# A change to a kernel

A Trainium2 kernel in raw Bass. Each change is traced through the code before it is run; then its result is given, and at the end why.

## The inputs

From the reference program:

~~~python
D_MODEL = 1024
BATCH = 1
SEQ = 256
DEPTH = 1
DEC_BATCH = 8
DEC_SEQ = 1
PAST_LEN = 2048
PAGE_SIZE = 128
GDN_HEADS = 4
GDN_DK = 128
GDN_DV = 128
CONV_WIDTH = 4
GDN_CHUNK = 64
MLA_HEADS = 4
MLA_NOPE = 128
MLA_ROPE = 64
MLA_V = 128
MLA_Q_RANK = 384
MLA_KV_RANK = 256
ROPE_THETA = 10000.0
Q_BLOCK = 128
MLA_SCALE = (MLA_NOPE + MLA_ROPE) ** -0.5
MEM_TOKENS = 256
X_HEADS = 4
X_HEAD_DIM = D_MODEL // X_HEADS
N_EXPERTS = 32
TOP_K = 4
D_FF = D_MODEL
SWIGLU_LIMIT = 7.0
SWIGLU_ALPHA = 1.702
NORM_EPS = 1e-6
GDN_QK_W = GDN_HEADS * GDN_DK
GDN_V_W = GDN_HEADS * GDN_DV
CONV_CH = 2 * GDN_QK_W + GDN_V_W
MLA_OUT_W = MLA_HEADS * MLA_V
MIX_WIDTH = GDN_V_W + MLA_OUT_W
IN_SPLITS = (CONV_CH, GDN_V_W, GDN_HEADS, GDN_HEADS, MLA_Q_RANK, MLA_KV_RANK, MLA_ROPE)
IN_COLS = CONV_CH + GDN_V_W + 2 * GDN_HEADS + MLA_Q_RANK + MLA_KV_RANK + MLA_ROPE
kernel_name = 'hybrid_gdn_mla_xmem_moe_step'
~~~

The reference program's inputs, by name, type and shape:

~~~text
x_prompt: float32 [1, 256, 1024]
x_sample: float32 [8, 1, 1024]
state_gdn: float32 [1, 8, 4, 128, 128]
state_conv: float32 [1, 8, 3, 1536]
cache_latent: float32 [160, 1, 128, 256]
cache_krope: float32 [160, 1, 128, 64]
page_table: int32 [8, 16]
cache_mem_k: float32 [1, 8, 256, 4, 256]
cache_mem_v: float32 [1, 8, 256, 4, 256]
mem_prompt: float32 [1, 256, 1024]
norm_mix: float32 [1, 1024]
w_in: float32 [1, 1024, 2760]
conv_w: float32 [1, 4, 1536]
a_log: float32 [1, 4]
dt_bias: float32 [1, 4]
gdn_norm: float32 [1, 128]
q_norm: float32 [1, 384]
w_uq: float32 [1, 384, 4, 192]
kv_norm: float32 [1, 256]
w_uk: float32 [1, 256, 4, 128]
w_uv: float32 [1, 256, 4, 128]
w_out: float32 [1, 1024, 1024]
norm_x: float32 [1, 1024]
mem_norm: float32 [1, 1024]
w_xq: float32 [1, 1024, 1024]
w_xk: float32 [1, 1024, 1024]
w_xv: float32 [1, 1024, 1024]
w_xo: float32 [1, 1024, 1024]
norm_ffn: float32 [1, 1024]
w_router: float32 [1, 1024, 32]
b_router: float32 [1, 32]
w_e1: float32 [1, 32, 1024, 2048]
b_e1: float32 [1, 32, 2048]
w_e2: float32 [1, 32, 1024, 1024]
b_e2: float32 [1, 32, 1024]
norm_final: float32 [1024]
~~~

## The kernel

This version passes the check below. Parts that the changes do not touch are left out, as marked.

~~~python
import numpy as np
import concourse.bass as bass
from concourse import mybir
F32 = mybir.dt.float32
BF16 = mybir.dt.bfloat16
I32 = mybir.dt.int32
ALU = mybir.AluOpType
ACT = mybir.ActivationFunctionType
AX = mybir.AxisListType.X
P = 128
D = 1024
KD = D // P
SEQ, DEC = 256, 8
TOK = SEQ + DEC
NT = 3
ROWS = (P, P, DEC)
H = 4
CHUNK = 64
CONV = 1536
CB = CONV // P
# ... lines 21 to 30 left out
MEM = 256
# ... lines 32 to 36 left out
C_ID, C_ONE, C_TRI, C_BLK, C_LVL = 0, 128, 256, 384, 512
# ... lines 38 to 51 left out
V_CONV, V_MIX, V_MEM, V_X, V_FFN, V_Q, V_GDN, V_ALL = 0, 48, 56, 64, 72, 80, 83, 84
# ... lines 53 to 83 left out
        self.sem, self.n = sem, 0
    def link(self, eng, ins):
        self.n += 1
        ins.then_inc(self.sem, 1)
        eng.wait_ge(self.sem, self.n)
class Arena:
    def __init__(self, tensor, at):
        self.tensor, self.at = tensor, at
    def take(self, shape, dt=F32):
        n = int(np.prod(shape[1:])) * (2 if dt is BF16 else 4) // 4
        ap = self.tensor[0:shape[0], self.at:self.at + n]
        self.at += n
        assert self.at <= self.tensor.shape[1], self.at
        if dt is not F32:
            ap = ap.bitcast(dt)
        if len(shape) > 2:
            names = "abcd"[:len(shape) - 1]
            ap = ap.rearrange(f"p ({' '.join(names)}) -> p {' '.join(names)}", **{k: n for k, n in zip(names, shape[1:])})
        return ap
def rep(ap, shape):
    return ap.unsqueeze(len(ap.shape)).broadcast_to(shape)
def rep1(ap, shape):
    return ap.unsqueeze(1).broadcast_to(shape)
def cols(t):
    return slice(t * P, t * P + ROWS[t])
def build(nc, x_prompt, x_sample, state_gdn, state_conv, cache_latent, cache_krope, page_table,
# ... lines 110 to 115 left out
    def sem(name, lasting=False):
        s = nc.alloc_semaphore(name)
        if not lasting:
            recent.append(s)
        return s
# ... lines 121 to 127 left out
    vec = keep("vec", [P, V_ALL])
    res = keep("res", [P, NT, D])
    xnT = keep("xnT", [P, KD, TOK])
    arena = keep("arena", [P, ARENA])
    small = keep("small", [P, 64])
    ps = nc.alloc_psum_tensor("ps", [P, 8, 512], F32)
    def c_(at, n=P, rows=P):
        return cst[0:rows, at:at + n]
    ident = c_(C_ID)
    dve_chain, act_chain, pool_chain = (Chain(sem(n, True)) for n in ("dve_steps", "act_steps", "pool_steps"))
    stored = sem("outputs_stored", True)
    n_stored = [0]
    def store(eng, dst, src):
# ... lines 141 to 146 stand in the diff
    x_factors, row_made, row_moved = sem("input_factors"), sem("factor_row_made"), sem("factor_row_moved")
    w_in_loaded = [sem(f"w_in{k}_loaded") for k in range(KD)]
# ... lines 149 to 151 left out
    def norm_steps(tag, src, tiles, gain_at, ready, ready_at, at, dst=None, kept=None, banks=range(8)):
        squared, varied, rooted, scaled = (sem(f"{tag}_{n}") for n in ("squared", "varied", "rooted", "scaled"))
        turned, emptied = sem(f"{tag}_turned"), sem(f"{tag}_emptied")
# ... lines 155 to 159 left out
        def squares(act):
            act.wait_ge(ready, ready_at)
            for t in tiles:
                act_chain.link(act, nc.scalar.activation(junk[0:ROWS[t], :], src[0:ROWS[t], t, :], ACT.Square,
                                                        accum_out=small[0:ROWS[t], t:t + 1]))
            nc.scalar.copy(small[:, 3:4], small[:, 3:4]).then_inc(squared, 1)
            act.wait_ge(varied, 1)
            nc.scalar.activation(small[:, 4:4 + n], small[:, 4:4 + n], ACT.Sqrt).then_inc(rooted, 1)
# ... lines 168 to 172 left out
        def scale(dve, i):
            t, place = tiles[i], i % 2 if kept is None else i
            if i >= 2 and kept is None:
                dve.wait_ge(turned, 2 * (i - 1))
            nc.vector.tensor_scalar(xs[0:ROWS[t], place, :], src[0:ROWS[t], t, :], small[0:ROWS[t], 8 + t:9 + t], None, ALU.mult).then_inc(scaled, 1)
        def turn(pe, i):
            r, place = ROWS[tiles[i]], i % 2 if kept is None else i
            pe.wait_ge(scaled, i + 1)
            for j in range(2):
# ... lines 182 to 186 left out
                last.then_inc(turned, 1)
        def take_out(dve, i):
            r = ROWS[tiles[i]]
            for j in range(2):
                dve.wait_ge(turned, 2 * i + j + 1)
                nc.vector.tensor_tensor(dst[:, 4 * j:4 * j + 4, cols(tiles[i])],
                                        ps[:, banks[(2 * i + j) % nb], :].rearrange("p (k n) -> p k n", k=4)[:, :, 0:r],
                                        rep(vec[:, gain_at + 4 * j:gain_at + 4 * j + 4], [P, 4, r]), ALU.mult).then_inc(emptied, 1)
        return squares, factors, scale, turn, take_out, emptied
    def normed_transposed(tag, src, tiles, *rest_of, **named):
        squares, factors, scale, turn, take_out, _ = norm_steps(tag, src, tiles, *rest_of, **named)
# ... lines 198 to 214 left out
    qkv = heads.take([P, CB, TOK])
# ... lines 216 to 222 left out
    AT_SIG = heads.at
    sig = heads.take([P, CB, TOK])
# ... lines 225 to 230 stand in the diff
    st = keepers.take([P, DEC * H, P])
    otok = keepers.take([P, NT, H, P])
    S = keepers.take([P, H, P])
    gsb = keepers.take([P, 104])
    eg = keepers.take([P, 104])
    gw = keepers.take([P, 8, NT * H])
# ... lines 237 to 275 left out
    rk = keepers.take([P, NT, 2 * H])
# ... lines 277 to 297 left out
    qk_ready, v_ready = sem("conv_qk_ready"), sem("conv_v_ready")
# ... lines 299 to 311 left out
    ap = {n: sem("att_" + n) for n in ("scored", "max", "exp", "probs", "turned", "pt_ready", "out")}
# ... lines 313 to 325 left out
    for _ in range(2):
# ... lines 327 to 334 left out
    def load_sequence(pool, b):
        for slots, rows in ((lat_slots, lat_rows), (kr_slots, kr_rows)):
            pool.indirect_dma_start(slots[b % NSLOT].rearrange("p i n -> p (i n)"), None, rows,
# ... lines 338 to 340 left out
    G_CUM, G_TOT, G_CH, G_SMP, G_BSMP, G_LEFT = 0, 8, 16, 32, 64, 96
    slots = Arena(arena, AT_SLOTS)
# ... lines 343 to 351 stand in the diff
    g1 = {n: sem("gdn_" + n) for n in (
        "squared", "summed", "added", "rooted", "inverted", "neg_abs", "exp", "plus1", "ln", "gates", "sums", "sums_read",
        "exp_sums", "rows_exp", "rows_made", "rows_off", "row_min", "dec_exp", "betas", "betas_read", "turned", "turned_read",
        "products")}
    with nc.Block() as block:
        @block.sync
        def _(sp):
# ... lines 359 to 383 left out
            sp.wait_ge(stored, n_stored[0])
# ... lines 385 to 387 left out
            pool.wait_ge(rest_proj, 7)
            load_sequence(pool, 0)
# ... lines 390 to 397 stand in the diff
                    for k in range(4):
                        last = pe.transpose(ps[:, 2 * t + j, k * P:(k + 1) * P], res[:, t, (4 * j + k) * P:(4 * j + k + 1) * P], ident)
                    last.then_inc(x_turned, 1)
# ... lines 401 to 403 left out
            last.then_inc(x_turned, 1)
            pe.wait_ge(x_moved, 5)
            for k in range(KD):
                pe.wait_ge(w_in_loaded[k], 16)
                for c in range(FIRST):
                    last = pe.matmul(ps[:, c, 0:TOK], win[:, k, c * P:(c + 1) * P], xnT[:, k, :],
# ... lines 410 to 415 stand in the diff
                    for t in range(NT):
                        r = ROWS[t]
                        last = pe.matmul(ps[:, 7, cols(t)], small[0:r, 8 + t:9 + t].broadcast_to([r, P]), c_(C_ID, r, r), start=True, stop=True)
# ... lines 419 to 541 left out
            for h in range(H):
# ... lines 543 to 549 left out
                last.then_inc(ap["scored"], 1)
# ... lines 551 to 570 left out
            for h in range(H):
                pe.wait_ge(ap["probs"], h + 1)
                if h == 2:
# ... lines 574 to 576 left out
                    pe.matmul(ps[0:DEC, 3, 0:DEC * H], krT[:, SEQ:TOK], qrp[:, 0, :, 0:H], start=False, stop=True).then_inc(ml["snew"], 1)
# ... lines 578 to 581 left out
                last.then_inc(ap["turned"], 1)
            for h in range(H):
                pe.wait_ge(ap["pt_ready"], h + 1)
# ... lines 585 to 587 left out
                pe.matmul(ps[:, bank, P:SEQ], vtok[:, 1, h * P:(h + 1) * P], pT[:, h, SEQ:384], start=False, stop=True).then_inc(ap["out"], 1)
        @block.vector
        def _(dve):
            link = lambda ins: dve_chain.link(dve, ins)
            link(nc.vector.memset(small[:, :], 0.0))
# ... lines 593 to 601 stand in the diff
                    nc.vector.tensor_tensor(xnT[:, 4 * j:4 * j + 4, cols(t)], ps[:, 2 * t + j, :].rearrange("p (k n) -> p k n", k=4),
                                            rep(vec[:, V_MIX + 4 * j:V_MIX + 4 * j + 4], [P, 4, P]), ALU.mult).then_inc(x_moved, 1)
            dve.wait_ge(x_turned, 5)
            nc.vector.tensor_tensor(xnT[:, :, SEQ:TOK], ps[:, 4, 0:KD * DEC].rearrange("p (k n) -> p k n", k=KD),
                                    rep(vec[:, V_MIX:V_MIX + KD], [P, KD, DEC]), ALU.mult).then_inc(x_moved, 1)
            dve.wait_ge(x_rooted, 1)
            nc.vector.reciprocal(small[:, 8:8 + NT], small[:, 4:4 + NT]).then_inc(x_factors, 1)
# ... lines 609 to 614 stand in the diff
            dve.wait_ge(hist_turned, 1)
            nc.vector.tensor_copy(cs[:, :, :, 0:3], ps[:, 7, 0:CB * 24].rearrange("p (c b j) -> p c b j", c=CB, j=3)).then_inc(hist_moved, 1)
            for c in range(CB):
                dve.wait_ge(conv_proj, c + 1)
                nc.vector.tensor_tensor(cs[:, c, :, 3], ps[:, c % FIRST, SEQ:TOK], row[:, SEQ:TOK], ALU.mult)
# ... lines 620 to 641 left out
            nc.vector.tensor_tensor(qkv[:, 0:2 * H, :], qkv[:, 0:2 * H, :], sig[:, 0:2 * H, :], ALU.mult).then_inc(qk_ready, 1)
            nc.vector.tensor_tensor(qkv[:, 2 * H:CB, :], qkv[:, 2 * H:CB, :], sig[:, 2 * H:CB, :], ALU.mult).then_inc(v_ready, 1)
            dve.wait_ge(v_ready, 1)
# ... lines 645 to 740 left out
            for t in range(2):
                dve.wait_ge(g1["betas"], t + 1)
                nc.vector.tensor_tensor(LT[:, t], decT[:, t], ps[:, (6, 3)[t], :].rearrange("p (h n) -> p h n", h=H), ALU.mult).then_inc(g1["betas_read"], 1)
            for t in range(2):
                dve.wait_ge(g1["turned"], t + 1)
# ... lines 746 to 748 left out
                nc.vector.tensor_tensor(vb[:, t], vt, rep(gw[:, 7, 4 * t:4 * t + 4], [P, H, P]), ALU.mult).then_inc(g1["turned_read"], 1)
# ... lines 750 to 752 left out
            def negative_max(h):
                dve.wait_ge(ap["scored"], h + 1)
                for a in (0, SEQ):
                    nc.vector.tensor_tensor(sc[:, h, a:a + P], ps[:, SC_BANKS[h], a:a + P], c_(C_CAUS), ALU.add)
                link(nc.vector.tensor_copy(sc[:, h, P:SEQ], ps[:, SC_BANKS[h], P:SEQ]))
                m = mx[:, 2 * h:2 * h + 2]
                nc.vector.tensor_reduce(m[:, 0:1], sc[:, h, 0:P], AX, ALU.max)
                link(nc.vector.tensor_reduce(m[:, 1:2], sc[:, h, P:384], AX, ALU.max))
                nc.vector.tensor_scalar(m, m, -MLA_SCALE, None, ALU.mult).then_inc(ap["max"], 1)
            def scaled(h):
                dve.wait_ge(ap["exp"], h + 1)
# ... lines 764 to 766 left out
                nc.vector.tensor_scalar(sc[:, h, P:384], sc[:, h, P:384], total[:, 1:2], None, ALU.mult).then_inc(ap["probs"], 1)
# ... lines 768 to 777 left out
            nc.vector.tensor_tensor(snew, ps[0:DEC, 3, 0:DEC * H].rearrange("p (b h) -> p b h", b=DEC), rep(c_(C_ID, DEC, DEC), [DEC, DEC, H]), ALU.mult).then_inc(ml["snew_read"], 1)
# ... lines 779 to 789 stand in the diff
            act.dma_start(vrow[V_CONV:V_MIX, :], conv_w[0].rearrange("j (c p) -> (j c) p", p=P)).then_inc(vec_loaded, 16)
# ... lines 791 to 816 left out
            nc.scalar.activation(sig, qkv[:, :, :], ACT.Sigmoid).then_inc(sig_done, 1)
# ... lines 818 to 820 left out
            nc.scalar.activation(sq[:, :, :], qkv[:, 0:2 * H, :], ACT.Square).then_inc(g1["squared"], 1)
# ... lines 822 to 828 left out
            nc.scalar.activation(rk, rk, ACT.Sqrt).then_inc(g1["rooted"], 1)
# ... lines 830 to 833 left out
            nc.scalar.activation(gw[:, 2, :], gw[:, 1, :], ACT.Exp).then_inc(g1["exp"], 1)
# ... lines 835 to 860 left out
            def exps(h):
                act.wait_ge(ap["max"], h + 1)
                for i, (a, b) in enumerate(((0, P), (P, 384))):
                    n = 2 * h + i
                    last = nc.scalar.activation(sc[:, h, a:b], sc[:, h, a:b], ACT.Exp, bias=mx[:, n:n + 1], scale=MLA_SCALE,
                                                accum_out=small[:, 38 + n:39 + n])
                last.then_inc(ap["exp"], 1)
# ... lines 868 to 884 left out
    def sampled_pe(pe, k):
# ... lines 886 to 899 left out
        def score():
            sb, sm_ = (k - 1) // 4, (k - 1) % 4
            pe.wait_ge(sa["even_moved"], 2 * k)
            pe.wait_ge(sa["odd_moved"], 2 * k)
            if sm_ == 0 and sb > 0:
                pe.wait_ge(sa["exp"], sb)
            for j in range(3):
                for i in range(4):
                    keys = KT[:, (k - 1) % 2, i // 2, :]
                    a = (0, P, 2 * P)[j] if i % 2 == 0 else (3 * P, 4 * P, 2 * P)[j]
                    lhs = qlp[:, j, sb, :] if j < 2 else qrp[:, i % 2, sb, :]
                    last = pe.matmul(ps[32 * i:32 * i + 32, 7, sm_ * P:(sm_ + 1) * P], lhs, keys[:, a:a + P],
                                     start=(j == 0), stop=(j == 2), tile_position=(0, 32 * i))
            last.then_inc(sa["scored"], 1)
# ... lines 914 to 937 left out
    def sampled_dve(dve, k):
# ... lines 939 to 943 left out
        for p in range(2 if b < DEC else 0):
            dve.wait_ge(sa["odd_turned"], 2 * k + p + 1)
            if k >= 2:
                dve.wait_ge(sa["scored"], k - 1)
# ... lines 948 to 951 left out
    def sampled_act(act, k):
        b, m = k // 4, k % 4
        def even(p):
            act.wait_ge(sa["even_turned"], 2 * k + p + 1)
            if k >= 2:
                act.wait_ge(sa["scored"], k - 1)
# ... lines 958 to 960 left out
        if b > 0 and m == 1:
# ... lines 962 to 964 left out
            nc.scalar.activation(Pb[:, :], ps[:, 7, :], ACT.Exp, bias=nmax[:, b - 1:b], scale=MLA_SCALE,
                                 accum_out=lsum[:, b - 1:b]).then_inc(sa["exp"], 1)
# ... lines 967 to 988 left out
        return range(k, k + PER_HEAD)
# ... lines 990 to 1007 stand in the diff
                nc.vector.tensor_copy(X[:, t], ps[:, 2 + t, :].rearrange("p (h n) -> p h n", h=H)).then_inc(x_ready, 1)
            for m in range(1, LEVELS):
                if m + 1 < LEVELS:
                    for t in range(2):
                        dve.wait_ge(y_made, 2 * (m - 1) + t + 1)
                        nc.vector.tensor_tensor(CT[:, t], LT[:, t], level(m + 1), ALU.mult).then_inc(c_ready, 1)
                for k in level_steps(m, False):
                    sampled_dve(dve, k)
                for t in range(2):
                    dve.wait_ge(z_made, 2 * (m - 1) + t + 1)
                    if m + 1 < LEVELS:
                        nc.vector.tensor_tensor(X[:, t], X[:, t], ps[:, t, :].rearrange("p (h n) -> p h n", h=H), ALU.subtract)
# ... lines 1020 to 1025 stand in the diff
                nc.vector.tensor_copy(wT[:, t], ps[:, 2 + t, :].rearrange("p (h n) -> p h n", h=H))
        @block.scalar
# ... lines 1028 to 1044 left out
            for k in range(STEP_SCAN):
                sampled_pool(pool, k)
# ... lines 1047 to 1053 stand in the diff
            for m in range(1, LEVELS):
                for t in range(2):
                    if m > 1:
                        pe.wait_ge(c_ready, 2 * (m - 2) + t + 1)
                    pe.wait_ge(x_ready, 2 * (m - 1) + t + 1)
# ... lines 1059 to 1072 left out
            for t in range(2):
                pe.wait_ge(x_ready, 2 * (LEVELS - 1) + t + 1)
                for h in range(H):
                    pe.matmul(ps[:, t, h * P:(h + 1) * P], XT[:, t, h, :], vb[:, t, h, :], start=True, stop=True)
# ... lines 1077 to 1083 stand in the diff
            for k in range(STEP_SCAN, STEP_HEAD):
                sampled_act(act, k)
# ... lines 1086 to 1090 left out
        def _(dve):
            for i in range(NC):
                t, r = i // 2, CHUNK * (i % 2)
                rows = slice(r, r + CHUNK)
                if i == 0:
                    nc.vector.tensor_copy(vnew[rows, t], u[rows, t]).then_inc(v_ready, 1)
                else:
                    dve.wait_ge(seen, i)
                    nc.vector.tensor_tensor(vnew[rows, t], u[rows, t], ps[rows, 0, :].rearrange("p (h n) -> p h n", h=H), ALU.subtract).then_inc(v_ready, 1)
                for k in chunk_steps(i, 0):
                    sampled_dve(dve, k)
                dve.wait_ge(add_made, i + 1)
                for h in range(H):
                    made = ps[:, 1, h * P:(h + 1) * P]
                    a = G_CH + 2 * (4 * t + h) + i % 2
                    if i == 0:
                        last = nc.vector.tensor_copy(S[:, h, :], made)
                    else:
                        last = nc.vector.scalar_tensor_tensor(S[:, h, :], S[:, h, :], eg[:, a:a + 1], made, ALU.mult, ALU.add)
# ... lines 1110 to 1121 stand in the diff
                t, r = i // 2, CHUNK * (i % 2)
                rows = slice(r, r + CHUNK)
                if i > 0:
                    pe.wait_ge(s_ready, i)
# ... lines 1126 to 1146 stand in the diff
    wk, wv, wout, wxq, wxo = (weight(at) for at in (AT_WK, AT_WV, AT_WOUT, AT_WXQ, AT_WXO))
    memt = Arena(arena, AT_MEMT).take([P, 2, D])
    mem_loaded, wk_loaded, wv_loaded, wout_loaded, wxq_loaded, wxo_loaded = (
        sem(n, True) for n in ("mem_loaded", "wk_loaded", "wv_loaded", "wout_loaded", "wxq_loaded", "wxo_loaded"))
    def load_w_out(sp, half):
        k = slice(4 * half, 4 * half + 4)
        sp.dma_start(wout[:, k], w_out[0, 512 * half:512 * (half + 1)].rearrange("(k p) n -> p k n", p=P)).then_inc(wout_loaded, 16)
    gn = {n: sem("gnorm_" + n) for n in ("sig", "var", "root", "ready", "turned")}
# ... lines 1155 to 1161 stand in the diff
            for half in range(2):
                load_w_out(sp, half)
            store(sp, gdn_prompt[0, 0].rearrange("h k v -> k h v"), S[:, :, :])
# ... lines 1165 to 1167 left out
            sp.wait_ge(sm["updated"], H)
            store(sp, gdn_sample[0].rearrange("b h k v -> k (b h) v"), st[:, :, :])
        @block.scalar
        def _(act):
            sampled_act(act, STEP_HEAD)
            act.wait_ge(sm["seen"], 1)
# ... lines 1174 to 1183 left out
            for k in range(STEP_HEAD, STEPS):
                sampled_pool(pool, k)
# ... lines 1186 to 1196 stand in the diff
            dve.wait_ge(sm["seen"], 1)
            s_k, s_q, k_t, v_t = ps[:, 0, 0:P], ps[:, 0, P:2 * P], ps[:, 1, 0:P], ps[:, 1, P:2 * P]
# ... lines 1199 to 1208 left out
            last.then_inc(sm["read"], 1)
            sampled_dve(dve, STEP_HEAD + 1)
            z = rest[:, :, Z0:Z0 + H * P]
            for h in range(H):
                if h == 1:
                    dve.wait_ge(sm["read"], 1)
# ... lines 1215 to 1221 left out
                dve.wait_ge(sm["outer"], h + 1)
# ... lines 1223 to 1226 left out
                last.then_inc(sm["updated"], 1)
                for k in head_steps(h):
                    sampled_dve(dve, k)
                if h == 2:
                    dve.wait_ge(gn["root"], 1)
                    link(nc.vector.reciprocal(gw[:, 1, :], gw[:, 1, :]))
                    nc.vector.tensor_tensor(o3, o3, rep(gw[:, 1, :], [P, NT * H, P]), ALU.mult).then_inc(gn["ready"], 1)
            for t in range(NT):
                dve.wait_ge(gn["turned"], t + 1)
                nc.vector.tensor_scalar(yT[:, 0:H, cols(t)], ps[:, t, :].rearrange("p (h n) -> p h n", h=H)[:, :, 0:ROWS[t]],
# ... lines 1237 to 1243 stand in the diff
            for h in range(H):
                pe.matmul(ps[32 * h:32 * h + DEC, 0, 2 * P:2 * P + 1], qk[:, h, :], c_(C_ONE, 1), start=True, stop=True, tile_position=(0, 32 * h))
            pe.wait_ge(state_loaded, 16)
            for padded, a in ((kz, 0), (qz, P)):
# ... lines 1248 to 1251 left out
            last.then_inc(sm["seen"], 1)
            sampled_pe(pe, STEP_HEAD)
            sampled_pe(pe, STEP_HEAD + 1)
            pe.wait_ge(sm["read"], 1)
            for h in range(H):
                if h >= 2:
                    pe.wait_ge(sm["updated"], h - 1)
                rows = slice(32 * h, 32 * h + DEC)
                for j in range(2):
                    last = pe.matmul(ps[:, 2 * (h % 2) + j, :], krow[rows, :], delta[rows, 4 * j:4 * j + 4, :], start=True, stop=True, tile_position=(32 * h, 0))
                last.then_inc(sm["outer"], 1)
# ... lines 1263 to 1265 left out
            for t in range(NT):
                pe.wait_ge(sm["updated"], 3 if t < 2 else 4)
# ... lines 1268 to 1270 left out
                last.then_inc(gn["turned"], 1)
    clear_semaphores()
    jn = {n: sem("join_" + n) for n in ("turned", "max", "exp", "coef", "coef_turned", "ready", "summed", "out_ready", "out", "y")}
# ... lines 1274 to 1282 left out
    def join_products(pe, stage):
        if stage == 0:
            pe.transpose(ps[0:DEC, 7, 0:P], lmax, ident)
            pe.transpose(ps[0:DEC, 7, P:2 * P], lsum, ident).then_inc(jn["turned"], 1)
# ... lines 1287 to 1308 left out
        nc.scalar.activation(part, part, ACT.Exp, scale=MLA_SCALE)
        nc.scalar.activation(own, own, ACT.Exp, scale=MLA_SCALE).then_inc(jn["exp"], 1)
    def join_weights(dve):
        link = lambda ins: dve_chain.link(dve, ins)
# ... lines 1313 to 1381 left out
    def load_cross_weights(sp):
# ... lines 1383 to 1386 left out
        sp.dma_start(wv, w_xv[0].rearrange("(k p) n -> p k n", p=P)).then_inc(wv_loaded, 16)
        sp.wait_ge(stored, states_stored)
        sp.dma_start(wxq, w_xq[0].rearrange("(k p) n -> p k n", p=P)).then_inc(wxq_loaded, 16)
    memT = Arena(arena, AT_WXO).take([P, KD, MEM])
    squares, factors, scale, turn, take_out, _ = norm_steps("mem", memt, (0, 1), V_MEM, mem_loaded, 16, AT_WXO + KD * MEM, dst=memT, banks=(5, 6))
# ... lines 1392 to 1414 left out
    mk = Arena(arena, AT_QX).take([P, 2, D])
    mkT = Arena(arena, AT_MKT).take([P, KD, MEM])
    mv = Arena(arena, AT_MV).take([P, 2, D])
    qxT = Arena(arena, AT_QX).take([P, KD, TOK])
    oxT = xnT
    G = 4
    Kx = Arena(arena, AT_WK).take([P, G, 2, D])
    Vx = Arena(arena, AT_WV).take([P, G, 2, D])
# ... lines 1423 to 1429 stand in the diff
    full = [sem(f"ring{s}_full", True) for s in range(RING)]
    free = [sem(f"ring{s}_free", True) for s in range(RING)]
    FILLS = 24
    def fill(sp, n, e):
# ... lines 1434 to 1438 left out
        else:
            k = 2 * ((n - 16) // 2)
            src = w_e2[0, bass.ds(e + x, 1), k * P:(k + 2) * P, :].rearrange("a (k p) n -> p (a k) n", p=P)
            sp.dma_start(ring[s].rearrange("p (k n) -> p k n", k=2), src).then_inc(full[s], 16)
    after_wxq = Arena(arena, AT_WXQ)
    scx = after_wxq.take([P, 8, MEM])
# ... lines 1445 to 1459 stand in the diff
            store(sp, memv_prompt[0, 0].rearrange("(t p) h n -> p t (h n)", p=P), mv)
# ... lines 1461 to 1463 left out
        def _(pe):
            def memory_part(i):
                t, n = PARTS[i]
                w = wk if i < 4 else wv
# ... lines 1468 to 1473 stand in the diff
                    for s in range(2):
# ... lines 1475 to 1494 stand in the diff
                            for t in range(2):
# ... lines 1496 to 1538 stand in the diff
            def part_out(i):
                t, n = PARTS[i]
                dve.wait_ge(kv_made, i + 1)
                nc.vector.tensor_copy((mk if i < 4 else mv)[:, t, n * 512:(n + 1) * 512], ps[:, i % 4, :]).then_inc(kv_moved, 1)
            def negative_max(h):
                dve.wait_ge(cx["scored"], h + 1)
                m = small[:, 30 + 2 * h:32 + 2 * h]
                link(nc.vector.tensor_reduce(m, ps[:, 4 + h, :].rearrange("p (q n) -> p q n", q=2), AX, ALU.max))
                nc.vector.tensor_scalar(m, m, -X_SCALE, None, ALU.mult).then_inc(cx["max"], 1)
            def probs_out(h):
                dve.wait_ge(cx["turned"], h + 1)
# ... lines 1550 to 1556 stand in the diff
                if i < NT:
                    take_out(dve, i)
# ... lines 1559 to 1583 stand in the diff
                                          "pt_ready", "out", "o_moved_act", "o_moved_dve", "o_turned", "o_done")}
    XPARTS = 3
    MAXR = -(-TOK // SLOTS)
# ... lines 1587 to 1615 left out
    after_wxq = Arena(arena, AT_WXQ)
# ... lines 1617 to 1664 left out
    with nc.Block() as block:
# ... lines 1666 to 1714 left out
        def _(pe):
# ... lines 1716 to 1794 left out
            def score(n):
                pe.wait_ge(sx["moved_act"], 2 * n + 2)
                pe.wait_ge(sx["moved_dve"], 2 * n + 2)
                for j in range(2):
                    for h in range(H):
                        last = pe.matmul(ps[32 * h:32 * h + 32, 4, 0:MEM], qpad[:, 2 * h + j, n, :], KTx[:, n % 2, 2 * h + j, :],
                                         start=(n == 0 and j == 0), stop=(n == DEC - 1 and j == 1), tile_position=(0, 32 * h))
                last.then_inc(sx["scored"], 1)
# ... lines 1803 to 1958 left out
        def _(act):
# ... lines 1960 to 1969 left out
            def squares(t, half=None):
                a, b = (0, D) if half is None else (512 * half, 512 * (half + 1))
                at = 3 if half == 0 else t
                return nc.scalar.activation(junk[t][0:ROWS[t], a:b], res[0:ROWS[t], t, a:b], ACT.Square, accum_out=stat[0:ROWS[t], at:at + 1])
# ... lines 1974 to 2060 left out
            def squares(t, a, b, at):
                act_chain.link(act, nc.scalar.activation(glu[0:ROWS[t], a:b], res[0:ROWS[t], t, a:b], ACT.Square, accum_out=small[0:ROWS[t], at:at + 1]))
# ... lines 2063 to 2169 left out
            nc.vector.tensor_scalar(pS[:, :], pS[:, :], small[:, 48:49], None, ALU.mult).then_inc(sx["probs"], 1)
# ... lines 2171 to 2173 left out
            nc.vector.tensor_copy(pST.rearrange("p s b h -> p s h b"), ps[:, 5, 0:2 * P].rearrange("p (s h b) -> p s h b", s=2, h=H)[:, :, :, 0:16]).then_inc(sx["pt_ready"], 1)
# ... lines 2175 to 2363 left out
~~~

## The check

Each version is built for the chip and then run in the instruction-level simulator with its race detector on. The run must end, and the outputs must be finite and agree with the reference within bounds. A version can fail by a data race, a semaphore race, a deadlock, NaN or inf, wrong values, a read of memory that it has not written, or a refusal by the build. The simulator fills memory that was never written with NaN and refuses most reads of bytes that still belong to an earlier tile.

## Change 1, to the kernel above

~~~diff
--- before.py
+++ after.py
@@ -141,6 +141,7 @@
         n_stored[0] += 16
         eng.dma_start(dst, src).then_inc(stored, 16)
     const_loaded, ident_loaded, x_loaded, vec_loaded = sem("const_loaded"), sem("ident_loaded"), sem("x_loaded", True), sem("vec_loaded")
+    gain_loaded, gain_turned = sem("gain_loaded"), sem("gain_turned")
     vec_turned, vec_moved, small_cleared = sem("vec_turned"), sem("vec_moved"), sem("small_cleared")
     tile_loaded = [sem(f"x_tile{t}_loaded") for t in range(NT)]
     x_turned, x_moved, x_rooted = sem("input_turned"), sem("input_moved"), sem("input_rooted")
@@ -225,6 +226,7 @@
     row = heads.take([P, TOK])
     junk_x = Arena(arena, AT_SIG).take([P, D])
     vrow = Arena(arena, AT_SIG + D).take([V_ALL, P])
+    gain_row = Arena(arena, AT_SIG + D + P).take([KD, P])
     yT = xnT
     AT_SLOTS = 2 * CACHED
     keepers = Arena(arena, AT_STATES)
@@ -343,9 +345,11 @@
     decT, X, CT, qTe, iT, kd, LT, kbe, vb, XT = (slots.take([P, 2, H, P]) for _ in range(10))
     Y, u, vnew, wT = decT, decT, X, CT
     for_sample = Arena(arena, AT_SLOTS)
-    kz, qz = (for_sample.take([P, H, DEC, DEC]) for _ in range(2))
-    qk = for_sample.take([P, H, DEC])
+    kz, qz = (keepers.take([P, H, DEC, DEC]) for _ in range(2))
+    qk = keepers.take([P, H, DEC])
     delta = for_sample.take([P, DEC, P])
+    def level(m):
+        return rep1(c_(C_LVL + m * P), [P, H, P])
     g, beta = gw[:, 6, :].rearrange("p (t h) -> p t h", h=H), gw[:, 7, :].rearrange("p (t h) -> p t h", h=H)
     state_loaded = sem("state_loaded", True)
     decay_loaded = sem("decay_loaded")
@@ -390,8 +394,8 @@
         @block.tensor
         def _(pe):
             pe.wait_ge(ident_loaded, 16)
-            pe.wait_ge(vec_loaded, 7 * 16)
-            pe.transpose(ps[:, 7, 0:V_ALL], vrow[:, :], c_(C_ID, V_ALL, V_ALL)).then_inc(vec_turned, 1)
+            pe.wait_ge(gain_loaded, 16)
+            pe.transpose(ps[:, 5, 0:KD], gain_row[:, :], c_(C_ID, KD, KD)).then_inc(gain_turned, 1)
             for t in range(2):
                 pe.wait_ge(tile_loaded[t], 16)
                 for j in range(2):
@@ -410,6 +414,9 @@
                                      start=(k == 0), stop=(k == KD - 1))
                     if k == KD - 1:
                         last.then_inc(conv_proj, 1)
+                if k == 1:
+                    pe.wait_ge(vec_loaded, 7 * 16)
+                    pe.transpose(ps[:, 7, 0:V_ALL], vrow[:, :], c_(C_ID, V_ALL, V_ALL)).then_inc(vec_turned, 1)
                 if k == 2:
                     pe.wait_ge(vec_moved, 1)
                     pe.wait_ge(x_factors, 1)
@@ -593,9 +600,8 @@
             nc.vector.memset(small[:, 48:49], EPS).then_inc(small_cleared, 1)
             nc.vector.memset(rest[:, 2, :], 0.0).then_inc(rest_cleared, 1)
             nc.vector.memset(cp[:, :, 0:TAPS - 1], 0.0)
-            dve.wait_ge(vec_turned, 1)
-            nc.vector.tensor_copy(vec[:, :], ps[:, 7, 0:V_ALL]).then_inc(vec_moved, 1)
-            dve.wait_ge(vec_moved, 1)
+            dve.wait_ge(gain_turned, 1)
+            link(nc.vector.tensor_copy(vec[:, V_MIX:V_MIX + KD], ps[:, 5, 0:KD]))
             for t in range(2):
                 for j in range(2):
                     dve.wait_ge(x_turned, 2 * t + j + 1)
@@ -609,6 +615,8 @@
             dve.wait_ge(x_factors, 1)
             for j in range(4):
                 nc.vector.tensor_copy(small[32 * j:32 * j + DEC, 11:12], small[0:DEC, 10:11])
+            dve.wait_ge(vec_turned, 1)
+            nc.vector.tensor_copy(vec[:, :], ps[:, 7, 0:V_ALL]).then_inc(vec_moved, 1)
             dve.wait_ge(row_made, 1)
             nc.vector.tensor_copy(row, ps[:, 7, 0:TOK]).then_inc(row_moved, 1)
             dve.wait_ge(row_moved, 1)
@@ -779,11 +787,14 @@
             for t in range(2):
                 dve.wait_ge(g1["products"], t + 1)
                 kk, qk = (ps[:, bank, :].rearrange("p (h n) -> p h n", h=H) for bank in KV_BANKS[t])
-                nc.vector.tensor_tensor(LT[:, t], LT[:, t], kk, ALU.mult)
+                link(nc.vector.tensor_tensor(LT[:, t], LT[:, t], kk, ALU.mult))
                 nc.vector.tensor_tensor(iT[:, t], decT[:, t], qk, ALU.mult)
+                link(nc.vector.tensor_tensor(CT[:, t], LT[:, t], level(0), ALU.mult))
+                nc.vector.tensor_tensor(XT[:, t], rep1(ident, [P, H, P]), CT[:, t], ALU.subtract)
         @block.scalar
         def _(act):
             act.dma_start(cst[:, 0:P], const_f32[:, 0:P]).then_inc(ident_loaded, 16)
+            act.dma_start(gain_row[:, :], norm_mix[0].rearrange("(k p) -> k p", p=P)).then_inc(gain_loaded, 16)
             for at, v, n in ((V_MIX, norm_mix, KD), (V_MEM, mem_norm, KD), (V_X, norm_x, KD),
                              (V_FFN, norm_ffn, KD), (V_Q, q_norm, 3), (V_GDN, gdn_norm, 1)):
                 act.dma_start(vrow[at:at + n, :], v[0].rearrange("(k p) -> k p", p=P)).then_inc(vec_loaded, 16)
@@ -990,18 +1001,12 @@
     def chunk_steps(i, second):
         k = STEP_SCAN + PER_CHUNK * (2 * i + second)
         return range(k, k + PER_CHUNK)
-    x0, x_turned, x_ready = sem("inv_first"), sem("inv_turned"), sem("inv_x_ready")
+    x_turned, x_ready = sem("inv_turned"), sem("inv_x_ready")
     c_ready, y_made, y_moved, z_made = sem("inv_c_ready"), sem("inv_y_made"), sem("inv_y_moved"), sem("inv_z_made")
     uw_made = sem("uw_made")
     with nc.Block() as block:
-        def level(m):
-            return rep1(c_(C_LVL + m * P), [P, H, P])
         @block.vector
         def _(dve):
-            link = lambda ins: dve_chain.link(dve, ins)
-            for t in range(2):
-                link(nc.vector.tensor_tensor(CT[:, t], LT[:, t], level(0), ALU.mult))
-                nc.vector.tensor_tensor(XT[:, t], rep1(ident, [P, H, P]), CT[:, t], ALU.subtract).then_inc(x0, 1)
             for t in range(2):
                 dve_chain.link(dve, nc.vector.tensor_tensor(CT[:, t], LT[:, t], level(1), ALU.mult))
                 dve.wait_ge(x_turned, t + 1)
@@ -1020,6 +1025,11 @@
                     nc.vector.tensor_tensor(XT[:, t], XT[:, t], ps[:, 2 + t, :].rearrange("p (h n) -> p h n", h=H), ALU.subtract).then_inc(x_ready, 1)
                 for k in level_steps(m, True):
                     sampled_dve(dve, k)
+            q_s, k_s = (qkv[:, i * H:(i + 1) * H, SEQ:TOK] for i in range(2))
+            for padded, x in ((kz, k_s), (qz, q_s)):
+                dve_chain.link(dve, nc.vector.memset(padded, 0.0))
+                nc.vector.tensor_copy(padded.rearrange("p h b n -> p h (b n)")[:, :, 0:DEC * DEC:DEC + 1], x)
+            nc.vector.tensor_tensor(qk, q_s, k_s, ALU.mult)
             for t in range(2):
                 dve.wait_ge(uw_made, t + 1)
                 nc.vector.tensor_copy(u[:, t], ps[:, t, :].rearrange("p (h n) -> p h n", h=H))
@@ -1047,7 +1057,6 @@
         @block.tensor
         def _(pe):
             for t in range(2):
-                pe.wait_ge(x0, t + 1)
                 for h in range(H):
                     last = pe.transpose(ps[:, 2 + t, h * P:(h + 1) * P], XT[:, t, h, :], ident)
                 last.then_inc(x_turned, 1)
@@ -1077,7 +1086,7 @@
                     last = pe.matmul(ps[:, 2 + t, h * P:(h + 1) * P], kbe[:, t, h, :], XT[:, t, h, :], start=True, stop=True)
                 last.then_inc(uw_made, 1)
     NC = SEQ // CHUNK
-    seen, v_ready, add_made, s_ready, o_made = (sem(n) for n in ("scan_seen", "scan_v_ready", "scan_add_made", "scan_s_ready", "scan_o_made"))
+    seen, v_ready, add_made, s_ready = (sem(n) for n in ("scan_seen", "scan_v_ready", "scan_add_made", "scan_s_ready"))
     with nc.Block() as block:
         @block.scalar
         def _(act):
@@ -1110,12 +1119,6 @@
                 last.then_inc(s_ready, 1)
                 for k in chunk_steps(i, 1):
                     sampled_dve(dve, k)
-            for t in range(2):
-                dve.wait_ge(o_made, t + 1)
-                dve_chain.link(dve, nc.vector.tensor_copy(otok[:, t], ps[:, t, :].rearrange("p (h n) -> p h n", h=H)))
-                rows = slice(CHUNK if t == 0 else 0, P)
-                dve_chain.link(dve, nc.vector.tensor_tensor(otok[rows, t], otok[rows, t], ps[rows, 2 + t, :].rearrange("p (h n) -> p h n", h=H), ALU.add))
-                nc.vector.tensor_tensor(otok[:, t], otok[:, t], rep(rk[:, t, 0:H], [P, H, P]), ALU.mult)
         @block.tensor
         def _(pe):
             for i in range(NC):
@@ -1126,21 +1129,19 @@
                     for h in range(H):
                         last = pe.matmul(ps[rows, 0, h * P:(h + 1) * P], wT[:, t, h, rows], S[:, h, :], start=True, stop=True)
                     last.then_inc(seen, 1)
-                    for h in range(H):
-                        pe.matmul(ps[rows, 2 + t, h * P:(h + 1) * P], qTe[:, t, h, rows], S[:, h, :], start=True, stop=True)
                 for k in chunk_steps(i, 0):
                     sampled_pe(pe, k)
                 pe.wait_ge(v_ready, i + 1)
+                for h in range(H):
+                    out = ps[rows, 2 + t, h * P:(h + 1) * P]
+                    if i > 0:
+                        pe.matmul(out, qTe[:, t, h, rows], S[:, h, :], start=True, stop=False)
+                    pe.matmul(out, iT[rows, t, h, rows], vnew[rows, t, h, :], start=(i == 0), stop=True)
                 for h in range(H):
                     last = pe.matmul(ps[:, 1, h * P:(h + 1) * P], kd[rows, t, h, :], vnew[rows, t, h, :], start=True, stop=True)
                 last.then_inc(add_made, 1)
                 for k in chunk_steps(i, 1):
                     sampled_pe(pe, k)
-            pe.wait_ge(s_ready, NC)
-            for t in range(2):
-                for h in range(H):
-                    last = pe.matmul(ps[:, t, h * P:(h + 1) * P], iT[:, t, h, :], vnew[:, t, h, :], start=True, stop=True)
-                last.then_inc(o_made, 1)
     AT_WK, AT_MEMT, AT_MV, AT_WOUT, AT_WV, AT_WXQ, AT_WXO = 0, 8192, 10240, 12288, 20480, 28672, 36864
     AT_QX, AT_MKT = AT_WOUT + 3 * D, AT_WOUT + 3 * D + KD * TOK
     weight = lambda at: Arena(arena, at).take([P, KD, D])
@@ -1155,7 +1156,7 @@
     place = Arena(arena, AT_HEADS)
     osq, sig = place.take([P, NT * H, P]), place.take([P, NT, H * P])
     o3 = otok[:, :, :, :].rearrange("p t h n -> p (t h) n")
-    sm = {n: sem("smp_" + n) for n in ("padded", "seen", "read", "outer", "updated")}
+    sm = {n: sem("smp_" + n) for n in ("seen", "read", "outer", "updated")}
     with nc.Block() as block:
         @block.sync
         def _(sp):
@@ -1186,11 +1187,8 @@
         @block.vector
         def _(dve):
             link = lambda ins: dve_chain.link(dve, ins)
-            q_s, k_s = (qkv[:, i * H:(i + 1) * H, SEQ:TOK] for i in range(2))
-            for padded, x in ((kz, k_s), (qz, q_s)):
-                link(nc.vector.memset(padded, 0.0))
-                nc.vector.tensor_copy(padded.rearrange("p h b n -> p h (b n)")[:, :, 0:DEC * DEC:DEC + 1], x)
-            nc.vector.tensor_tensor(qk, q_s, k_s, ALU.mult).then_inc(sm["padded"], 1)
+            for t in range(2):
+                nc.vector.tensor_tensor(otok[:, t], ps[:, 2 + t, :].rearrange("p (h n) -> p h n", h=H), rep(rk[:, t, 0:H], [P, H, P]), ALU.mult)
             nc.vector.memset(otok[:, 2], 0.0)
             link(nc.vector.tensor_scalar(decay_row[:, 1:2], decay_row[:, 0:1], -1.0, None, ALU.mult))
             sampled_dve(dve, STEP_HEAD)
@@ -1237,7 +1235,6 @@
                                         vec[:, V_GDN:V_GDN + 1], None, ALU.mult)
         @block.tensor
         def _(pe):
-            pe.wait_ge(sm["padded"], 1)
             for i, a in ((1, 0), (2, P)):
                 for h in range(H):
                     pe.matmul(ps[32 * h:32 * h + DEC, 1, a:a + P], qkv[:, i * H + h, SEQ:TOK], ident, start=True, stop=True, tile_position=(0, 32 * h))
@@ -1423,7 +1420,6 @@
     kx_loaded = [sem(f"xkey{b}_loaded", True) for b in range(G)]
     vx_loaded = sem("xvalue_loaded", True)
     squares, factors, scale, turn, take_out, x_emptied = norm_steps("x", res, (0, 1, 2), V_X, x_loaded, 32, AT_WOUT, banks=(6, 7))
-    keys_stored = [0]
     RING = 12
     AT_RING = (AT_MEMT, AT_WOUT, AT_MV, AT_MKT, *(AT_WK + 2048 * i for i in range(4)), *(AT_WV + 2048 * i for i in range(4)))
     ring = [arena[:, at:at + 2048] for at in AT_RING]
@@ -1445,15 +1441,14 @@
     pTx = after_wxq.take([P, H, 2, SEQ])
     X_SCALE = XD ** -0.5
     kv_made, kv_moved, mk_turned, mkT_ready = sem("kv_made"), sem("kv_moved"), sem("mk_turned"), sem("mkT_ready")
-    PARTS = ((0, 0), (0, 1), (1, 0), (1, 1), (0, 0), (1, 0), (0, 1), (1, 1))
-    cx = {n: sem("cross_" + n) for n in ("q_made", "q_moved", "scored", "max", "exp", "probs", "turned", "pt_ready", "out", "out_moved")}
+    PARTS = 2 * ((0, 0), (0, 1), (1, 0), (1, 1))
+    cx = {n: sem("cross_" + n) for n in ("keys_stored", "q_made", "q_moved", "scored", "max", "exp", "probs", "turned", "pt_ready", "out", "out_moved")}
     with nc.Block() as block:
         @block.sync
         def _(sp):
             fill(sp, 0, 0)
             sp.wait_ge(kv_moved, 4)
-            store(sp, memk_prompt[0, 0].rearrange("(t p) h n -> p t (h n)", p=P), mk)
-            keys_stored[0] = n_stored[0]
+            sp.dma_start(memk_prompt[0, 0].rearrange("(t p) h n -> p t (h n)", p=P), mk).then_inc(cx["keys_stored"], 16)
             for b in range(G):
                 sp.dma_start(Kx[:, b], cache_mem_k[0, b].rearrange("(s p) h n -> p s (h n)", p=P)).then_inc(kx_loaded[b], 16)
             sp.wait_ge(kv_moved, 8)
@@ -1468,6 +1463,19 @@
                 for k in range(KD):
                     last = pe.matmul(ps[:, i % 4, :], memT[:, k, cols(t)], w[:, k, n * 512:(n + 1) * 512], start=(k == 0), stop=(k == KD - 1))
                 last.then_inc(kv_made, 1)
+            def query(c):
+                if c >= 4:
+                    pe.wait_ge(cx["q_moved"], c - 3)
+                for k in range(KD):
+                    last = pe.matmul(ps[:, c % 4, 0:TOK], wxq[:, k, c * P:(c + 1) * P], xnT[:, k, :], start=(k == 0), stop=(k == KD - 1))
+                last.then_inc(cx["q_made"], 1)
+            def score(h):
+                pe.wait_ge(mkT_ready, h + 1)
+                pe.wait_ge(cx["q_moved"], 2 * h + 2)
+                for q in range(2):
+                    for k in range(2):
+                        last = pe.matmul(ps[:, 4 + h, q * MEM:(q + 1) * MEM], qxT[:, 2 * h + k, q * P:(q + 1) * P], mkT[:, 2 * h + k, :], start=(k == 0), stop=(k == 1))
+                last.then_inc(cx["scored"], 1)
             def probs_turned(h):
                 pe.wait_ge(cx["probs"], h + 1)
                 for q in range(2):
@@ -1475,20 +1483,20 @@
                         last = pe.transpose(ps[:, 4 + h, s * SEQ + q * P:s * SEQ + (q + 1) * P], scx[:, 2 * h + q, s * P:(s + 1) * P], ident)
                 last.then_inc(cx["turned"], 1)
             pe.wait_ge(wk_loaded, 16)
-            for i in range(4):
+            for i in range(8):
+                if i == 4:
+                    pe.wait_ge(wv_loaded, 16)
+                if i >= 4:
+                    pe.wait_ge(kv_moved, i - 3)
                 memory_part(i)
                 if i < NT:
                     turn(pe, i)
             pe.wait_ge(wxq_loaded, 16)
             pe.wait_ge(x_emptied, 2 * NT)
-            for c in range(KD):
+            for c in range(6):
                 if c < 4:
-                    pe.wait_ge(kv_moved, c + 1)
-                else:
-                    pe.wait_ge(cx["q_moved"], c - 3)
-                for k in range(KD):
-                    last = pe.matmul(ps[:, c % 4, 0:TOK], wxq[:, k, c * P:(c + 1) * P], xnT[:, k, :], start=(k == 0), stop=(k == KD - 1))
-                last.then_inc(cx["q_made"], 1)
+                    pe.wait_ge(kv_moved, c + 5)
+                query(c)
                 if c == 3:
                     for j in range(4):
                         for k in range(2):
@@ -1496,43 +1504,43 @@
                                 b = 2 * j + k
                                 last = pe.transpose(ps[:, 4 + j, (2 * k + t) * P:(2 * k + t + 1) * P], mk[:, t, b * P:(b + 1) * P], ident)
                         last.then_inc(mk_turned, 1)
+            for h in range(3):
+                score(h)
+            query(6)
+            query(7)
+            score(3)
+            for h in range(3):
+                probs_turned(h)
             pe.wait_ge(cx["q_moved"], KD)
-            for h in range(H):
-                pe.wait_ge(mkT_ready, h + 1)
-                for q in range(2):
-                    for k in range(2):
-                        last = pe.matmul(ps[:, 4 + h, q * MEM:(q + 1) * MEM], qxT[:, 2 * h + k, q * P:(q + 1) * P], mkT[:, 2 * h + k, :], start=(k == 0), stop=(k == 1))
-                last.then_inc(cx["scored"], 1)
-            pe.wait_ge(wv_loaded, 16)
-            memory_part(4)
-            probs_turned(0)
-            probs_turned(1)
-            memory_part(5)
-            probs_turned(2)
-            probs_turned(3)
-            memory_part(6)
-            memory_part(7)
             for k in range(KD):
-                pe.wait_ge(cx["pt_ready"], H)
-                pe.wait_ge(kv_moved, 6 if k < 4 else 8)
+                if k == 4:
+                    probs_turned(3)
+                pe.wait_ge(cx["pt_ready"], k // 2 + 1)
                 for s in range(2):
-                    last = pe.matmul(ps[:, 4 + k if k < 4 else k - 4, 0:SEQ], mv[:, s, k * P:(k + 1) * P], pTx[:, k // 2, s, :], start=(s == 0), stop=(s == 1))
+                    last = pe.matmul(ps[:, k, 0:SEQ], mv[:, s, k * P:(k + 1) * P], pTx[:, k // 2, s, :], start=(s == 0), stop=(s == 1))
                 last.then_inc(cx["out"], 1)
         @block.scalar
         def _(act):
-            squares(act)
-            act.wait_ge(stored, keys_stored[0])
-            for c in range(KD):
+            def query_out(c):
                 act.wait_ge(cx["q_made"], c + 1)
                 if c == 0:
                     act.wait_ge(mk_turned, 4)
                 nc.scalar.copy(qxT[:, c, :], ps[:, c % 4, 0:TOK]).then_inc(cx["q_moved"], 1)
-            for h in range(H):
+            def exps(h):
                 act.wait_ge(cx["max"], h + 1)
                 for i in (2 * h, 2 * h + 1):
                     last = nc.scalar.activation(scx[:, i, :], ps[:, 4 + h, (i % 2) * MEM:(i % 2 + 1) * MEM], ACT.Exp,
                                                 bias=small[:, 30 + i:31 + i], scale=X_SCALE, accum_out=small[:, 38 + i:39 + i])
                 last.then_inc(cx["exp"], 1)
+            squares(act)
+            act.wait_ge(cx["keys_stored"], 16)
+            for c in range(6):
+                query_out(c)
+            for h in range(3):
+                exps(h)
+            query_out(6)
+            query_out(7)
+            exps(3)
         @block.vector
         def _(dve):
             link = lambda ins: dve_chain.link(dve, ins)
@@ -1550,7 +1558,7 @@
                 nc.vector.tensor_copy(pTx[:, h, :, :].rearrange("p s n -> p (s n)"), ps[:, 4 + h, :]).then_inc(cx["pt_ready"], 1)
             factors(dve)
             scale(dve, 0)
-            for i in range(4):
+            for i in range(8):
                 if i < NT - 1:
                     scale(dve, i + 1)
                 part_out(i)
@@ -1559,25 +1567,30 @@
             for j in range(4):
                 dve.wait_ge(mk_turned, j + 1)
                 nc.vector.tensor_copy(mkT[:, 2 * j:2 * j + 2, :].rearrange("p k n -> p (k n)"), ps[:, 4 + j, :]).then_inc(mkT_ready, 1)
-            negative_max(0)
-            for h in range(H):
-                if h + 1 < H:
-                    negative_max(h + 1)
+            def probs(h):
                 dve.wait_ge(cx["exp"], h + 1)
                 total = small[:, 38 + 2 * h:40 + 2 * h]
                 link(nc.vector.reciprocal(total, total))
                 nc.vector.tensor_tensor(scx[:, 2 * h:2 * h + 2, :], scx[:, 2 * h:2 * h + 2, :], rep(total, [P, 2, MEM]), ALU.mult).then_inc(cx["probs"], 1)
-            part_out(4)
+            def out_moved(k):
+                dve.wait_ge(cx["out"], k + 1)
+                nc.vector.tensor_copy(oxT[:, k, 0:SEQ], ps[:, k, 0:SEQ]).then_inc(cx["out_moved"], 1)
+            negative_max(0)
+            negative_max(1)
+            probs(0)
+            negative_max(2)
+            probs(1)
+            probs(2)
+            negative_max(3)
             probs_out(0)
             probs_out(1)
-            part_out(5)
+            probs(3)
             probs_out(2)
+            for k in range(4):
+                out_moved(k)
             probs_out(3)
-            part_out(6)
-            part_out(7)
-            for k in range(KD):
-                dve.wait_ge(cx["out"], k + 1)
-                nc.vector.tensor_copy(oxT[:, k, 0:SEQ], ps[:, 4 + k if k < 4 else k - 4, 0:SEQ]).then_inc(cx["out_moved"], 1)
+            for k in range(4, KD):
+                out_moved(k)
     clear_semaphores()
     memory_stored = n_stored[0]
     sx = {n: sem("scross_" + n) for n in ("cleared", "q_ready", "turned", "moved_act", "moved_dve", "scored", "max", "exp", "probs", "p_turned",
~~~

### Trace

1. Hunks in order.
- `gain_loaded`, `gain_turned` are new, with `gain_row` at `AT_SIG + D + P`.
- `kz`, `qz`, `qk` move from `for_sample` to `keepers`; `delta` now starts at `AT_SLOTS`; `level` moves up.
- PE transposes `gain_row` into bank 5 first; the `vrow` transpose into bank 7 moves to k == 1.
- DVE copies the gain into `vec[:, V_MIX:...]`, and the full `vec` later.
- The first block also forms `CT` and `XT`; `x0` goes.
- Padding moves into the inverse block; `sm["padded"]` goes.
- The scan accumulates its outputs in banks 2 and 3; `o_made` goes; `otok` is formed in the sample block.
- Cross block: `keys_stored` becomes a semaphore, all eight memory parts run first, and queries 6 and 7 run after scores 0 to 2. The outputs use bank k.

2. Gain. `vrow` takes P columns after `junk_x`, so `gain_row` follows it without overlap, inside `sig` (12 * 264 = 3168 words, and 1024 + 256 are used). Its [8, 128] transpose uses the 8 x 8 identity and writes [128, 8] of bank 5. DVE waits `gain_turned`, copies through `link`, and only then makes `x_moved`; PE waits `x_moved` 5 before the convolution can write bank 5. This closes.

3. Does the late copy of `vec` overtake its readers, or stall? PE makes `vec_turned` after `x_moved` 5, so the earlier gain reads are over. At k == 2 PE waits `vec_moved` and `x_factors`. DVE makes `x_factors` first, then waits `vec_turned` (made at k == 1), then `row_made`, which PE makes after `vec_moved`. No cycle; bank 7 passes from PE to DVE and back.

4. `kz`, `qz`, `qk` add 256 + 256 + 32 words to `keepers`. The base and the neighbouring region are in left-out lines, so the sum cannot be formed. In the inverse block the memset is linked before the strided copy (0:64:9, eight elements). The first reader is PE in the sample block, two block ends later. `delta` then covers only `decT`/`u`, whose last reader is the scan.

5. `CT` and `XT` in the first block. `LT` is linked before `CT`, and `CT` before `XT`. PE reads `XT` in the next block, as it reads `wT` across a block end with no semaphore. Whether other first-block buffers share those slot bytes is in left-out lines.

6. Scan. For i = 0: rows 0:64, t = 0, each head one `iT` matmul with start and stop. For i = 1: rows 64:128, `qTe` with start=True, then `iT` with start=False on the same columns, back to back. The Trainium skill says a `first_mm` clears the bits of its bank and quadrants; the next head's start follows a finished group, so no partial sum is lost. i = 3 is the same in bank 3. `S` is read before `add_made`, and DVE writes `S` after `add_made`. The sample block reads banks 2 and 3 on DVE ahead of its `sm["read"]`, and PE rewrites them only after `sm["read"]`. Both close. Whether `otok` has an earlier reader on another engine lies in left-out lines.

7. Cross block, memory parts. Part 4 goes to bank 0 and waits `kv_moved` 1; part 7 waits 4. Queries 0 to 3 wait `kv_moved` 5 to 8, so `mv` is complete before any output matmul. `Kx` overwrites `wk` after `kv_moved` 4, when parts 0 to 3 are done. `keys_stored` is waited at 16 before `qxT` overwrites `mk`, and `mk_turned` 4 also precedes. These close.

8. Cross block, waits. Act does query_out 0 to 5, exps 0 to 2, query_out 6 and 7, exps 3. Score 3 needs `q_moved` 8, hence exps 2, hence max 3, which DVE makes after probs 0. Then exps 3 needs max 4, made after scored 4. Outputs 0 to 3 need `pt_ready` 1, 1, 2, 2; DVE then moves them and does probs_out 3, which k = 6 needs. No deadlock. Banks 0 to 3 are free by `q_moved` KD; banks 4 to 7 by `pt_ready` 3 and 4.

9. The queries have moved past the exps. Which memory do the exps write? `after_wxq = Arena(arena, AT_WXQ)` and `scx = after_wxq.take([P, 8, MEM])` put `scx` at words 0 to 2048 from `AT_WXQ`. `wxq` is `weight(AT_WXQ)`, [P, 8, 1024] of F32 at the same base. The name says it lives after `wxq` is finished; before the change all eight queries came ahead of the first score, so every exp came later.

10. By hand now. `query(6)` reads `wxq[:, k, 768:896]`; for k = 0 that is words 768 to 896. `query(7)` reads 896 to 1024 for k = 0, and 1920 to 2048 for k = 1. `exps(0)` writes `scx` 0 and 1, words 0 to 512: no overlap. `exps(1)` writes `scx` 2 and 3, words 512 to 1024, with 3 being exactly 768 to 1024. So it overwrites the k = 0 weights of both late queries. `exps(2)` writes 1024 to 1536, which misses 1792 to 2048.

11. Does anything order `exps(1)` after `query(7)`? Act waits `cx["max"]` 2. DVE makes that from `negative_max(1)`, which waits `cx["scored"]` 2, made by `score(1)`. On PE `score(2)`, `query(6)` and `query(7)` come after `score(1)`, so `scored` 2 says nothing about them. The reverse order is missing too: `query(6)` waits only `q_moved` 3 and `score(2)` `q_moved` 6, both made before the exps. DVE `probs(1)`, which scales those bytes, waits only exp 2. The read of `wxq` and the writes of `scx` are unordered.

12. Does `pTx` add another? It starts at word 2048, and its first write follows `negative_max(3)`, which waits scored 4, made after `query(7)`. No.

13. Weighing. Steps 9 to 11 give a pair of SBUF accesses with no happens-before path on any schedule, which a race detector should report even where timing spares the values. Overwritten weights would otherwise show as wrong values, but later. Left-out placements in steps 4 to 6 could hide something earlier, with less support. The forecast is a data race between `exps(1)` and queries 6 and 7 over `wxq`.

Verdict before the run: it fails with a data race (chance of passing: 4 in 100).

### Result

The version failed with a data race.

~~~text
RaceCondition: Single-core race (core 0)
WRITE(arena) without proper synchronization with prior op READ(arena) which is PE instruction #1854, but this WRITE is only synchronized with PE instructions through #1849.
Prior Instruction I-3928 :  PE Matmult wait:S[cross_q_moved]>=3 out=[dt.float32@ps_set+1024:[[4096, 128], [1, 264]]] in=[dt.float32@xnT_set:[[2112, 128], [1, 264]], dt.float32@arena_set+29440:[[45680, 128], [1, 128]]] start_tensor_calc=True stop_tensor_calc=False tile_size=(128, 128) tile_position=(0, 0) 
Current Instruction I-4027 : ACT Activation out=[dt.float32@arena_set+29440:[[45680, 128], [1, 256]], dt.float32@small_set+41:[[64, 128], [1, 1]]] in=[dt.float32@ps_set+2816:[[4096, 128], [1, 256]], dt.float32@small_set+33:[[64, 128], [1, 1]], 0.0625, 0] func=ActivationFunctionType.Exp  update:S[cross_exp]++1
~~~

## Trying a fix

Steps 10 and 11 found this fault. `arena_set+29440` is `AT_WXQ` + 768: I-3928 is `query(6)` at k = 0, and I-4027 the i = 3 half of `exps(1)`. Both late queries must precede `score(1)`, whose `scored` count releases `exps(1)`.

~~~diff
--- before.py
+++ after.py
@@ -1505,9 +1505,9 @@
                                 last = pe.transpose(ps[:, 4 + j, (2 * k + t) * P:(2 * k + t + 1) * P], mk[:, t, b * P:(b + 1) * P], ident)
                         last.then_inc(mk_turned, 1)
-            for h in range(3):
-                score(h)
+            score(0)
             query(6)
             query(7)
-            score(3)
+            for h in range(1, H):
+                score(h)
             for h in range(3):
                 probs_turned(h)
~~~

`scored` 2 now follows both late queries on PE, so `exps(1)` and `probs(1)` are ordered behind them. `exps(0)` may still overlap them, but writes only words 0 to 512, which neither reads. The queries need `q_moved` 3 and 4, made before any exp, so no wait cycle appears. Banks 2 and 3 stay held until `query_out(6)` and `query_out(7)`. A fault in later or left-out code remains the main risk. Chance of passing: 88 in 100.

The patched version passed the check.

The run reported no race, and in the code the reads of `wxq` by both late queries now precede `exps(1)` (the patched version was not run on a chip). The patch cures the fault and gives up the late queries' overlap with `exps(1)` and `exps(2)`; they still follow `score(0)`. The cause's "Both late queries must precede `score(1)`" is too strong: an Act wait for `cx["q_made"]` 8 before `exps(1)` would also order them.

## Why change 1 failed

Rule, from the Trainium skill's architecture page: engines are ordered by semaphores, and unsynchronised access to one memory is a real hazard. A count made by a compute instruction covers its engine's earlier compute, not what comes later in its stream. Before the change, `pe.wait_ge(cx["q_moved"], KD)` stood ahead of every score, so all reads of `wxq` preceded any exponential. With the change, the count that releases `exps(1)` covers neither late query, so a chip could overwrite weights still in use.

The trace in hindsight. The forecast was right: steps 9, 10 and 11 decide the case and hold. Step 12 also holds for the patched version, where `pTx` keeps its place and its first write still follows `scored` 4. Steps 4, 5 and 6 left the base of `keepers`, the neighbours in the slots and earlier readers of `otok` open on left-out lines. The patched version keeps those edits and passed, so the check raised nothing there. Step 5 is wrong in its comparison with `wT`: the scan reads `wT` only for i > 0, after `pe.wait_ge(s_ready, i)`, and DVE makes that count after it has written `wT`. The first read of `XT` has no such wait in the printed lines, only the block end; the patched version keeps it so and passed.

To carry over. When reads are moved later in an engine's stream, list the buffers placed over their operands. For each later write that touches the bytes read, check that a semaphore chain or an explicit drain puts it after the moved reads, not just after earlier work on that engine.
